# RWKV-7 block-triangular inverse: the V product of each doubling step merged into one pass over two PSUM banks, with operand placement and semaphore counts reworked

A Trainium2 kernel in raw Bass, reviewed for correctness before it was run.

## The reference

~~~python
import math
import jax, jax.numpy as jnp
from jax import lax
import numpy as np
D_MODEL = 1024
BATCH = 1
SEQ = 256
DEPTH = 2
MEM_LEN = 256
XA_HEADS = 4
XA_HEAD_DIM = D_MODEL // XA_HEADS
D_FF = 256 * ((8 * D_MODEL // 3 + 255) // 256)
BRANCH_W = D_MODEL // 2
S5_GROUP = 16
S5_GROUPS = BRANCH_W // S5_GROUP
S5_STATE = 64
LRU_HEADS = 8
LRU_HEAD_DIM = BRANCH_W // LRU_HEADS
LRU_CONV = 4
LRU_C = 8.0
RW_HEAD_DIM = 64
RW_HEADS = BRANCH_W // RW_HEAD_DIM
RW_DECAY_RANK = 64
RW_A_RANK = 64
RW_GATE_RANK = 128
RW_COLS = 3 * BRANCH_W + RW_DECAY_RANK + RW_A_RANK + RW_GATE_RANK
N_BRANCH = 3
IN_COLS = BRANCH_W + 2 * BRANCH_W + RW_COLS + N_BRANCH * D_MODEL
IN_SPLITS = [BRANCH_W, 2 * BRANCH_W, 3 * BRANCH_W, 3 * BRANCH_W + RW_COLS]
RW_SPLITS = [BRANCH_W, 2 * BRANCH_W, 3 * BRANCH_W, 3 * BRANCH_W + RW_DECAY_RANK,
             3 * BRANCH_W + RW_DECAY_RANK + RW_A_RANK]
ALPHA = (2 * DEPTH) ** 0.25
BETA = (8 * DEPTH) ** -0.25
LN_EPS = 1e-5
RW_GN_EPS = 64e-5
kernel_name = "hybrid_s5_rglru_rwkv7_deepnorm_trunk"
F32 = jnp.float32
def layer_norm(x, g, b):
    xf = x.astype(F32)
    mu = jnp.mean(xf, -1, keepdims=True)
    var = jnp.mean(jnp.square(xf - mu), -1, keepdims=True)
    return ((xf - mu) * lax.rsqrt(var + LN_EPS) * g + b).astype(x.dtype)
def swiglu(x, wg, wu, wd):
    return (jax.nn.silu(x @ wg) * (x @ wu)) @ wd
def _lin_op(e1, e2):
    a1, b1 = e1
    a2, b2 = e2
    return a1 * a2, a2 * b1 + b2
def token_shift(z):
    return jnp.pad(z, ((0, 0), (1, 0), (0, 0)))[:, :-1]
def s5_branch(u, lam_re, lam_im, log_dt, b_re, b_im, c_re, c_im, d, glu_w1, glu_w2):
    bsz, seq, _ = u.shape
    uf = u.astype(F32).reshape(bsz, seq, S5_GROUPS, S5_GROUP)
    lam = lax.complex(lam_re.astype(F32), lam_im.astype(F32))
    dt = jnp.exp(log_dt.astype(F32))[:, None]
    lam_bar = jnp.exp(lam * dt)
    b_mat = lax.complex(b_re.astype(F32), b_im.astype(F32))
    c_mat = lax.complex(c_re.astype(F32), c_im.astype(F32))
    b_bar = ((lam_bar - 1.0) / lam)[..., None] * b_mat
    bu = jnp.einsum('bsgc,gpc->bsgp', uf.astype(jnp.complex64), b_bar)
    a_el = jnp.broadcast_to(lam_bar, (1, seq, S5_GROUPS, S5_STATE))
    _, states = lax.associative_scan(_lin_op, (a_el, bu), axis=1)
    y = jnp.real(jnp.einsum('bsgp,gcp->bsgc', states, c_mat))
    y = y + d.astype(F32).reshape(S5_GROUPS, S5_GROUP) * uf
    y = jax.nn.gelu(y.reshape(bsz, seq, BRANCH_W)).astype(u.dtype)
    return (y @ glu_w1) * jax.nn.sigmoid(y @ glu_w2)
def causal_depthwise_conv(x, w, b):
    ch = x.shape[-1]
    out = lax.conv_general_dilated(
        x, w[:, None, :].astype(x.dtype), window_strides=(1,), padding=[(LRU_CONV - 1, 0)],
        dimension_numbers=('NWC', 'WIO', 'NWC'), feature_group_count=ch)
    return out + b
def rglru_branch(zx, zy, conv_w, conv_b, wa, ba, wx, bx, lam, w_out):
    bsz, seq, _ = zx.shape
    xc = causal_depthwise_conv(zx, conv_w, conv_b)
    xh = xc.reshape(bsz, seq, LRU_HEADS, LRU_HEAD_DIM)
    gate_r = jax.nn.sigmoid((jnp.einsum('bshi,hij->bshj', xh, wa).reshape(bsz, seq, BRANCH_W) + ba).astype(F32))
    gate_i = jax.nn.sigmoid((jnp.einsum('bshi,hij->bshj', xh, wx).reshape(bsz, seq, BRANCH_W) + bx).astype(F32))
    log_a = -LRU_C * gate_r * jax.nn.softplus(-lam.astype(F32))
    a = jnp.exp(log_a)
    mult = jnp.sqrt(-jnp.expm1(2.0 * log_a))
    b_in = mult * gate_i * xc.astype(F32)
    _, h = lax.associative_scan(_lin_op, (a, b_in), axis=1)
    y = (h * jax.nn.gelu(zy.astype(F32))).astype(zx.dtype)
    return y @ w_out
def rwkv7_scan(r, w, k, v, a, b):
    bsz, _, h, n = r.shape
    def step(state, inp):
        r_t, w_t, k_t, v_t, a_t, b_t = inp
        sa = jnp.einsum('bhvk,bhk->bhv', state, a_t)
        state = (state * w_t[:, :, None, :] + sa[..., None] * b_t[:, :, None, :]
                 + v_t[..., None] * k_t[:, :, None, :])
        return state, jnp.einsum('bhvk,bhk->bhv', state, r_t)
    xs = tuple(jnp.moveaxis(t, 1, 0) for t in (r, w, k, v, a, b))
    _, ys = lax.scan(step, jnp.zeros((bsz, h, n, n), F32), xs)
    return jnp.moveaxis(ys, 0, 1)
def rwkv7_branch(z, mu, w0, w_up, a0, a_up, g_up, k_k, k_a, r_k, ln_g, ln_b, w_out):
    bsz, seq, _ = z.shape
    z = z + mu * (token_shift(z) - z)
    r, k, v, wd, ad, gd = jnp.split(z, RW_SPLITS, axis=-1)
    w_log = -jax.nn.softplus(-(w0 + jnp.tanh(wd) @ w_up).astype(F32)) - 0.5
    decay = jnp.exp(-jnp.exp(w_log))
    a = jax.nn.sigmoid((a0 + ad @ a_up).astype(F32))
    g = jax.nn.sigmoid(gd) @ g_up
    def heads(t):
        return t.astype(F32).reshape(bsz, seq, RW_HEADS, RW_HEAD_DIM)
    kk = heads(k * k_k)
    kk = kk * lax.rsqrt(jnp.sum(kk * kk, -1, keepdims=True) + 1e-12)
    k = k.astype(F32) * (1.0 + (a - 1.0) * k_a)
    rh, kh, vh, ah, wh = heads(r), heads(k), heads(v), heads(a), heads(decay)
    y = rwkv7_scan(rh, wh, kh, vh, -kk, kk * ah)
    y_mu = jnp.mean(y, -1, keepdims=True)
    y_var = jnp.mean(jnp.square(y - y_mu), -1, keepdims=True)
    y = ((y - y_mu) * lax.rsqrt(y_var + RW_GN_EPS)).reshape(bsz, seq, BRANCH_W) * ln_g + ln_b
    bonus = jnp.sum(rh * kh * r_k, -1, keepdims=True) * vh
    y = (y + bonus.reshape(bsz, seq, BRANCH_W)) * g
    return y.astype(z.dtype) @ w_out
def cross_attention(x, mem, wq, wkv, wo):
    bsz, seq, _ = x.shape
    q = (x @ wq).reshape(bsz, seq, XA_HEADS, XA_HEAD_DIM)
    k, v = jnp.split(mem @ wkv, 2, axis=-1)
    k = k.reshape(bsz, -1, XA_HEADS, XA_HEAD_DIM)
    v = v.reshape(bsz, -1, XA_HEADS, XA_HEAD_DIM)
    s = jnp.einsum('bshd,bmhd->bhsm', q, k).astype(F32) * (XA_HEAD_DIM ** -0.5)
    p = jax.nn.softmax(s, axis=-1).astype(x.dtype)
    o = jnp.einsum('bhsm,bmhd->bshd', p, v).reshape(bsz, seq, D_MODEL)
    return o @ wo
def setup_inputs(seed: int = 0) -> dict:
    key = jax.random.key(seed)
    ks = iter(jax.random.split(key, 64))
    L, D, F, W = DEPTH, D_MODEL, D_FF, BRANCH_W
    G, P, C = S5_GROUPS, S5_STATE, S5_GROUP
    def nrm(shape, scale):
        return jax.random.normal(next(ks), shape, F32) * scale
    def unif(shape, lo, hi):
        return jax.random.uniform(next(ks), shape, F32, lo, hi)
    def gain(shape):
        return 1.0 + nrm(shape, 0.02)
    lru_s = unif((L, W), 0.9, 0.999) ** (1.0 / LRU_C)
    inp = {}
    inp['x'] = nrm((BATCH, SEQ, D), 1.0)
    inp['mem'] = nrm((BATCH, MEM_LEN, D), 1.0)
    inp['ffn1_wg'] = nrm((L, D, F), D ** -0.5)
    inp['ffn1_wu'] = nrm((L, D, F), D ** -0.5)
    inp['ffn1_wd'] = nrm((L, F, D), BETA * F ** -0.5)
    inp['ln1_g'] = gain((L, D))
    inp['ln1_b'] = nrm((L, D), 0.01)
    inp['w_in'] = nrm((L, D, IN_COLS), D ** -0.5)
    inp['s5_lam_re'] = -0.5 + nrm((L, G, P), 0.01)
    inp['s5_lam_im'] = math.pi * jnp.arange(P, dtype=F32) + nrm((L, G, P), 0.01)
    inp['s5_log_dt'] = unif((L, G), math.log(1e-3), math.log(1e-1))
    inp['s5_b_re'] = nrm((L, G, P, C), (2 * C) ** -0.5)
    inp['s5_b_im'] = nrm((L, G, P, C), (2 * C) ** -0.5)
    inp['s5_c_re'] = nrm((L, G, C, P), (2 * P) ** -0.5)
    inp['s5_c_im'] = nrm((L, G, C, P), (2 * P) ** -0.5)
    inp['s5_d'] = nrm((L, W), 1.0)
    inp['s5_glu_w1'] = nrm((L, W, D), W ** -0.5)
    inp['s5_glu_w2'] = nrm((L, W, D), W ** -0.5)
    inp['lru_conv_w'] = nrm((L, LRU_CONV, W), LRU_CONV ** -0.5)
    inp['lru_conv_b'] = nrm((L, W), 0.01)
    inp['lru_wa'] = nrm((L, LRU_HEADS, LRU_HEAD_DIM, LRU_HEAD_DIM), LRU_HEAD_DIM ** -0.5)
    inp['lru_ba'] = nrm((L, W), 0.01)
    inp['lru_wx'] = nrm((L, LRU_HEADS, LRU_HEAD_DIM, LRU_HEAD_DIM), LRU_HEAD_DIM ** -0.5)
    inp['lru_bx'] = nrm((L, W), 0.01)
    inp['lru_lambda'] = jnp.log(lru_s) - jnp.log1p(-lru_s)
    inp['lru_w_out'] = nrm((L, W, D), W ** -0.5)
    inp['rw_mu'] = unif((L, RW_COLS), 0.0, 1.0)
    inp['rw_w0'] = jnp.linspace(-6.0, -1.0, W, dtype=F32) + nrm((L, W), 0.1)
    inp['rw_w_up'] = nrm((L, RW_DECAY_RANK, W), 0.1 * RW_DECAY_RANK ** -0.5)
    inp['rw_a0'] = nrm((L, W), 0.1)
    inp['rw_a_up'] = nrm((L, RW_A_RANK, W), 0.1 * RW_A_RANK ** -0.5)
    inp['rw_g_up'] = nrm((L, RW_GATE_RANK, W), RW_GATE_RANK ** -0.5)
    inp['rw_k_k'] = 0.85 + nrm((L, W), 0.02)
    inp['rw_k_a'] = gain((L, W))
    inp['rw_r_k'] = nrm((L, RW_HEADS, RW_HEAD_DIM), 0.1)
    inp['rw_ln_g'] = gain((L, W))
    inp['rw_ln_b'] = nrm((L, W), 0.01)
    inp['rw_w_out'] = nrm((L, W, D), W ** -0.5)
    inp['mix_w_out'] = nrm((L, D, D), BETA * D ** -0.5)
    inp['ln2_g'] = gain((L, D))
    inp['ln2_b'] = nrm((L, D), 0.01)
    inp['xa_wq'] = nrm((L, D, D), D ** -0.5)
    inp['xa_wkv'] = nrm((L, D, 2 * D), D ** -0.5)
    inp['xa_wo'] = nrm((L, D, D), BETA * D ** -0.5)
    inp['ln3_g'] = gain((L, D))
    inp['ln3_b'] = nrm((L, D), 0.01)
    inp['ffn2_wg'] = nrm((L, D, F), D ** -0.5)
    inp['ffn2_wu'] = nrm((L, D, F), D ** -0.5)
    inp['ffn2_wd'] = nrm((L, F, D), BETA * F ** -0.5)
    inp['ln4_g'] = gain((L, D))
    inp['ln4_b'] = nrm((L, D), 0.01)
    return inp
def reference(x, mem, ffn1_wg, ffn1_wu, ffn1_wd, ln1_g, ln1_b, w_in,
              s5_lam_re, s5_lam_im, s5_log_dt, s5_b_re, s5_b_im, s5_c_re, s5_c_im, s5_d,
              s5_glu_w1, s5_glu_w2,
              lru_conv_w, lru_conv_b, lru_wa, lru_ba, lru_wx, lru_bx, lru_lambda, lru_w_out,
              rw_mu, rw_w0, rw_w_up, rw_a0, rw_a_up, rw_g_up, rw_k_k, rw_k_a, rw_r_k,
              rw_ln_g, rw_ln_b, rw_w_out,
              mix_w_out, ln2_g, ln2_b,
              xa_wq, xa_wkv, xa_wo, ln3_g, ln3_b,
              ffn2_wg, ffn2_wu, ffn2_wd, ln4_g, ln4_b):
    bsz, seq, _ = x.shape
    for l in range(DEPTH):
        x = layer_norm(ALPHA * x + 0.5 * swiglu(x, ffn1_wg[l], ffn1_wu[l], ffn1_wd[l]), ln1_g[l], ln1_b[l])
        z = x @ w_in[l]
        z_s5, z_lx, z_ly, z_rw, z_gate = jnp.split(z, IN_SPLITS, axis=-1)
        y_s5 = s5_branch(z_s5, s5_lam_re[l], s5_lam_im[l], s5_log_dt[l], s5_b_re[l], s5_b_im[l],
                         s5_c_re[l], s5_c_im[l], s5_d[l], s5_glu_w1[l], s5_glu_w2[l])
        y_lru = rglru_branch(z_lx, z_ly, lru_conv_w[l], lru_conv_b[l], lru_wa[l], lru_ba[l],
                             lru_wx[l], lru_bx[l], lru_lambda[l], lru_w_out[l])
        y_rw = rwkv7_branch(z_rw, rw_mu[l], rw_w0[l], rw_w_up[l], rw_a0[l], rw_a_up[l], rw_g_up[l],
                            rw_k_k[l], rw_k_a[l], rw_r_k[l], rw_ln_g[l], rw_ln_b[l], rw_w_out[l])
        gates = jax.nn.sigmoid(z_gate.reshape(bsz, seq, N_BRANCH, D_MODEL))
        merged = gates[:, :, 0] * y_s5 + gates[:, :, 1] * y_lru + gates[:, :, 2] * y_rw
        x = layer_norm(ALPHA * x + merged @ mix_w_out[l], ln2_g[l], ln2_b[l])
        x = layer_norm(ALPHA * x + cross_attention(x, mem, xa_wq[l], xa_wkv[l], xa_wo[l]), ln3_g[l], ln3_b[l])
        x = layer_norm(ALPHA * x + 0.5 * swiglu(x, ffn2_wg[l], ffn2_wu[l], ffn2_wd[l]), ln4_g[l], ln4_b[l])
    return x
_drawn_inputs = setup_inputs
def setup_inputs(seed=0):
    import zlib
    import numpy as np
    out = dict(_drawn_inputs(seed))
    spreads = {}
    factors = {'ln1_b': 3.478,
     's5_lam_re': 64.0,
     's5_lam_im': 64.0,
     's5_log_dt': 64.0,
     's5_b_re': 64.0,
     's5_b_im': 64.0,
     's5_c_re': 64.0,
     's5_c_im': 64.0,
     'lru_conv_b': 8.0,
     'lru_ba': 200.0,
     'lru_bx': 64.0,
     'rw_w_up': 8.0,
     'rw_a0': 8.0,
     'rw_a_up': 8.0,
     'rw_k_k': 130.291,
     'rw_k_a': 8.0,
     'rw_ln_g': 8.0,
     'rw_ln_b': 35.707,
     'ln2_b': 3.469,
     'ln3_b': 3.683,
     'ln4_b': 3.533}
    for name, (base, spread) in spreads.items():
        noise = np.random.default_rng([zlib.crc32(name.encode()), seed]).standard_normal(out[name].shape)
        drawn = base * np.exp(spread * noise) if base else spread * noise
        out[name] = __import__('jax').numpy.asarray(drawn.astype(out[name].dtype))
    for name, factor in factors.items():
        out[name] = (out[name] * factor).astype(out[name].dtype)
    return out
~~~

## The kernel before

This version passed the check below.

Parts that the change does not touch are left out, as marked.

~~~python
from contextlib import ExitStack
import concourse.bass as bass
import numpy as np
from concourse import mybir
ALU = mybir.AluOpType
ACT = mybir.ActivationFunctionType
AX = mybir.AxisListType
F32 = mybir.dt.float32
F32R = mybir.dt.float32r
P = 128
D = 1024
T = 256
M = 256
L = 2
F = 2816
W = 512
NF = F // P
ND = D // P
NW = W // P
NT = T // P
H = T // 2
NS = 16
C = 64
NC = T // C
NQ = NW * NC
XH = 4
RW0 = 3 * W
RWT = 14
GATE0 = RW0 + RWT * P
ALPHA = (2 * L) ** 0.25
LN_EPS = 1e-5
GN_EPS = 64e-5
RAW = 6
SPLIT = 3
PIECE = 1024
HELD = 4
EDEC = float(np.exp(-0.5))
MAGIC = 1.5 * 2.0 ** 23
TWO_PI = 2.0 * np.pi
PI_A = 6.28125
PI_B = float(np.float32(TWO_PI - PI_A).view(np.uint32) & np.uint32(0xFFFFF000)) and float(
    np.array([np.float32(TWO_PI - PI_A).view(np.uint32) & np.uint32(0xFFFFF000)], np.uint32).view(np.float32)[0])
PI_C = float(TWO_PI - PI_A - PI_B)
ROWS_A = [("lam_re", NS), ("lam_im", NS), ("log_dt", NS), ("s5_d", NW), ("conv_w", 4 * NW), ("conv_b", NW),
          ("ba", NW), ("bx", NW), ("lam", NW), ("mu", RWT), ("w0", NW), ("a0", NW), ("k_k", NW), ("k_a", NW),
          ("r_k", NW), ("gn_g", NW), ("gn_b", NW)]
ROWS_B = [(f"ln{n}_{x}", ND) for n in range(4) for x in "gb"]
CONST = [("ident", P), ("heads", P), ("maskG", P), ("strictT", C), ("off1T", C)] + \
# ... lines 49 to 56 left out
CCOL, NCONST = columns(CONST)
PCOL_A, NA = columns(ROWS_A)
PCOL_B, NB = columns(ROWS_B, P)
# ... lines 60 to 102 left out
BANKS_OF = {"rowsT": 1, "memT": 4, "cT": 2, "bT": 4, "k0": 1, "s5o": 1, "g0": 2, "u0": 2, "g1": 2, "u1": 2, "z": 1, "gate": 1, "w1": 2, "w2": 2,
            "lru": 2, "rw": 2, "k": 1, "v": 1, "q": 1, "attn": 1}
NOT_WEIGHTS = ("attn", "rowsT", "cT", "bT", "k0", "s5o", "memT")
PLAN = plan()
WIDE = ("g0", "u0", "g1", "u1")
PIECES = [(kind, j, m) for kind, j in PLAN if kind not in NOT_WEIGHTS for m in range(2)]
INDEX = {x: n for n, x in enumerate(PIECES)}
PLAIN = ("w1", "w2", "lru", "rw")
POOL_LO = [("g0", 0, 0), ("g1", 0, 0), ("z", 0, 0)]
SPLIT_AT = {}
LO_AT = {}
# ... lines 114 to 118 left out
SPLITS = list(SPLIT_AT)
ROTA = [(x, b) for x in PLAN for b in range(BANKS_OF.get(x[0], 0))]
ROTA_AT = {x: n for n, x in enumerate(ROTA)}
ZORD = [x[1] for x in PLAN if x[0] == "z"]
def trunk(nc, io, consts, out):
    with ExitStack() as ctx:
# ... lines 125 to 135 left out
        def sem(name, n=None):
            s = nc.alloc_semaphore(name)
# ... lines 138 to 173 left out
        HALF_PI, TINY, GNE, NEG_HALF, LNE, ONE, ZERO = (ccol(k) for k in range(7))
# ... lines 175 to 184 left out
        BK = view(reg_a, 4096, NW, NC, 2, C)
# ... lines 186 to 194 left out
        G = view(reg_r, 0, NQ * 2, P)
        BKtok = view(reg_r, 4096, NQ, P)
        SV = view(reg_r, 6144, NC, 8, C)
        memT = [rounded("memT_hi", r_at, 0, ND, M), rounded("memT_lo", r_at, 2048, ND, M)]
# ... lines 199 to 203 left out
        V_AT = 1024 + 8 * (T + 1)
        LX_AT = 1024 + RWT * (T + 1)
# ... lines 206 to 214 left out
        W_ = view(reg_z, 1024, NQ, C)
        Y_ = view(reg_z, 2048, 2, NQ // 2, C)
        V_ = view(reg_z, 3072, 2, NQ // 2, C)
        yT = view(reg_z, 1024, NW, T)
        AR = view(work, 0, NW, NC, 2, C)
# ... lines 220 to 229 left out
        M_ = X_ = view(work, 5120, NQ, C)
# ... lines 231 to 265 left out
        sp8, sp8n, omka, alam = (small_cols(n, NW) for n in ("sp8", "sp8n", "omka", "alam"))
        pC = small_cols("pC", NQ).rearrange("p (t c) -> p t c", t=NW)
        kkn = small_cols("kkn", 2 * NT * NW)
        nmax, rsum, rinv = (small_cols(n, 2 * XH) for n in ("nmax", "rsum", "rinv"))
        assert used[0] <= 512
        banks = [ctx.enter_context(nc.psum_tensor(f"bank{b}", [P, 512], F32)) for b in range(4)]
        upper = ctx.enter_context(nc.psum_tensor("banks4to7", [P, 2048], F32))
# ... lines 273 to 281 left out
        s_pre = nc.alloc_semaphore("identity_loaded")
        s_prex = [nc.alloc_semaphore(f"x_loaded{t}") for t in range(NT)]
        s_cst = nc.alloc_semaphore("constants_loaded")
        s_preT = nc.alloc_semaphore("prologue_turned")
        s_preX = nc.alloc_semaphore("prologue_split")
        s_preA = nc.alloc_semaphore("prologue_act")
        s_preD = nc.alloc_semaphore("prologue_dve")
        s_zero = nc.alloc_semaphore("zeros_written")
        s_last = [nc.alloc_semaphore(f"last_norm_done{t}") for t in range(NT)]
        s_out = nc.alloc_semaphore("output_stored")
# ... lines 292 to 360 left out
        s_dec = sem("rwkv_decay_sums", 1)
        s_exp = sem("rwkv_exponentials", 3)
        s_rk = sem("rwkv_rk", 1)
        s_rks = sem("rwkv_rk_scaled", 4)
        s_bon = sem("rwkv_bonus_sums", 1)
        s_ops = sem("rwkv_operands", 1)
        s_tok = sem("rwkv_turned", 2)
        s_toke = sem("rwkv_turned_evac_act", 4)
        s_tokv = sem("rwkv_turned_evac_dve", 4)
        s_G = sem("rwkv_G", 4)
        s_Ge = sem("rwkv_G_masked", 8)
        s_N = sem("rwkv_N", 5)
        s_Nb = sem("rwkv_N_masked", 6)
        s_Me = sem("rwkv_N_unit_diagonal", 1)
        s_Wi = sem("rwkv_W_unit_diagonal", 1)
        s_Vi = sem("rwkv_V_unit_diagonal", 1)
        s_Y = sem("rwkv_Y", 10)
        s_Ye = sem("rwkv_Y_masked", 10)
        s_W = sem("rwkv_W_product", 8)
        s_Wa = sem("rwkv_W_evac_act", 4)
        s_Wd = sem("rwkv_W_evac_dve", 4)
        s_V = sem("rwkv_V_product", 18)
        s_Va = sem("rwkv_V_evac_act", 9)
        s_Vd = sem("rwkv_V_evac_dve", 9)
        s_U = sem("rwkv_U", 4)
        s_Ue = sem("rwkv_U_evac", 8)
        s_Sa = sem("rwkv_Sa", 4)
        s_Sae = sem("rwkv_Sa_evac", 4)
        s_Sn = sem("rwkv_state_product", 3)
        s_S = sem("rwkv_state", 3)
        s_y = sem("rwkv_y", 4)
        s_ye = sem("rwkv_y_evac", 8)
        s_mean = sem("rwkv_mean", 1)
        s_yc = sem("rwkv_centred", 1)
        s_ysq = sem("rwkv_centred_squared", 1)
        s_var = sem("rwkv_variance", 1)
        s_gnr = sem("rwkv_std", 1)
        s_yrw = sem("rwkv_gated", 1)
        s_gact = sem("gates_activated", 12)
        s_glu = sem("glu_sigmoid", 4)
        s_m = sem("merged_banks_read", 12)
        s_acc = sem("token_banks_multiplied", 12)
        s_bonr = sem("rwkv_bonus_read", 1)
        s_dtx = sem("log_dt_rows_spread", 1)
        s_zz = sem("row_zeros_written", 2)
# ... lines 406 to 485 left out
        def split_index(kind, j, m=1, ahead=0, l=None, further=True):
            i = min(SPLIT_AT[number(kind, j, m, l)] + ahead, len(SPLITS) - 1)
            if further and i + 1 < len(SPLITS) and SPLITS[i + 1] == SPLITS[i] + 1:
                i += 1
            return i
# ... lines 491 to 577 left out
        def _(pe):
# ... lines 579 to 593 left out
            def mm3(o, a, b, first, last, **kw):
                mm(o, a[0], b[0], start=first, stop=False, **kw)
                mm(o, a[0], b[1], start=False, stop=False, **kw)
                return mm(o, a[1], b[0], start=False, stop=last, **kw)
            def half_chunk(kind, j, m, src, ready=None):
                if kind in PLAIN:
                    n = number(kind, j, m)
# ... lines 601 to 617 left out
                else:
# ... lines 619 to 622 left out
                    for i, k in enumerate(range(ND) if kind == "k" else (4, 5, 0, 1, 6, 7, 2, 3)):
                        if ready is not None and i % 2 == 0:
                            ready(k // 2)
                        last = mm3(o[:, m * T:(m + 1) * T], [x[:, k, :] for x in w], [x[:, k, :] for x in src],
# ... lines 627 to 674 left out
            def token_last(kind, j, src):
                ws = [take(kind, j, m) for m in range(2)]
                for t in range(NT):
                    for h in range(2):
                        for m, w in enumerate(ws):
                            last = mm3(banks[4 + 2 * t + h][:, :], [x[:, held(kind, j) + m, t * P:(t + 1) * P] for x in src],
                                       [x[:, 0, 512 * h:512 * (h + 1)] for x in w], False, m == 1)
                            if t == 1 and h == 1:
                                last.then_inc(s_piece, 1)
                            elif m == 1:
                                last.then_inc(s_acc, 1)
            def ffn(i):
                for kind, j in ffn_items(i):
                    if kind[0] in "gu":
                        if kind == "g0" and j == 0 and layer[0] == 0:
                            first_chunk(kind, j, None)
                            pe.wait_ge(s_cst, 16)
                        elif kind[0] == "g" and j == 0:
                            first_chunk(kind, j, 2 if i else -1)
                        else:
# ... lines 695 to 704 left out
                    else:
                        if j == 0 and (i or layer[0]):
                            pe.wait_ge(*at(s_lny, 3 * NT * i))
                        pe.wait_ge(*at(s_hl, i * (NF // 2) + j + 1))
# ... lines 709 to 733 left out
            def s5_k0():
                o = claim("k0", 0)
                for t in range(NW):
                    for i in range(2):
                        for q in range(4):
                            c = slice(32 * q, 32 * q + 32)
                            last = mm(o[c, 32 * t:32 * t + 32], b_bd[i][:, t, c], view(cT, 512 * i, NW, P)[:, t, c],
                                      start=(t == 0 and i == 0), stop=(i == 1), skip_group_check=True)
                last.then_inc(s_k0, 1)
            pe.wait_ge(s_pre, 16)
# ... lines 744 to 753 left out
            for l in range(L):
# ... lines 755 to 764 left out
                def s5_in(t):
# ... lines 766 to 771 left out
                    for i in range(2):
                        for j, w in enumerate((bT1, bT)):
                            for q in range(4):
                                r = slice(32 * q, 32 * q + 32)
                                last = mm(banks[4 + q][:, H * i:H * i + H], view(w, 512 * i, NW, P)[r, t, :],
                                          zu2[r, t, :, j], start=(j == 0), stop=(j == 1))
                                if i == 1 and j == 1 and q >= 2:
                                    last.then_inc(s_bu, 1)
                def s5_out(t):
# ... lines 781 to 838 left out
                last.then_inc(s_ss, 1)
                half_chunk("gate", 1, 0, xT)
                for t in range(NW):
                    last = mm(bank(6 + t // 2, 2, T)[:, t % 2, :], ups[:, W + t * P:W + (t + 1) * P],
                              lora_in[:, 1, :], start=True, stop=True)
                last.then_inc(s_lora, 1)
                half_chunk("gate", 1, 1, xT)
                pe.wait_ge(*at(s_nrr, 1))
                for i in range(NW * NT):
# ... lines 848 to 860 left out
                pe.wait_ge(*at(s_bonr, 1))
                for q in range(NQ):
                    last = nc.tensor.transpose(banks[4 + q // 4][:, (q % 4) * P:(q % 4 + 1) * P],
                                               BK[:, q // NC, q % NC, :, :], ident)
# ... lines 865 to 868 left out
                pe.wait_ge(*at(s_tokv, 2))
                for q in range(NQ):
                    t, c = q // NC, q % NC
                    a = V_AT + t * (T + 1) + 1 + C * c - C
# ... lines 873 to 879 left out
                for g in range(2):
# ... lines 881 to 883 left out
                    last.then_inc(s_lg, 1)
                half_chunk("w1", 1, 0, zu)
                for g in range(4):
                    if g == 0:
                        pe.wait_ge(*at(s_lga, 8))
                    if g == 2:
                        half_chunk("w1", 1, 1, zu)
                    if g >= 2:
                        pe.wait_ge(*at(s_Ge, 2 * (g - 1)))
# ... lines 893 to 902 left out
                pe.wait_ge(*at(s_Ge, 6))
                for q in range(0, NQ, 2):
                    for par, qp in ((0, 0), (1, 1), (0, 1), (1, 0)):
                        last = turned_product(par, q + qp, banks[4 + par][C * qp:C * qp + C, q // 2 * C:q // 2 * C + C])
                last.then_inc(s_N, 1)
                half_chunk("w2", 1, 0, zu)
                pe.wait_ge(*at(s_Ge, 8))
                pe.wait_ge(*at(s_Nb, 2))
                for q in range(NQ):
                    for par in range(2):
                        last = turned_product(par, q, banks[6 - 2 * par + q // 8][C * par:C * par + C,
                                                                                 (q % 8) * C:(q % 8 + 1) * C])
                        if q == NQ - 1:
                            last.then_inc(s_N, 1)
                half_chunk("w2", 1, 1, zu)
                pe.wait_ge(*at(s_Nb, 4))
                for q in range(NQ):
                    for par in range(2):
                        r = slice(C * par, C * par + C)
                        last = mm(banks[6 - 2 * par + q // 8][r, (q % 8) * C:(q % 8 + 1) * C],
                                  AR[r, q // NC, q % NC, 0, :], BK[r, q // NC, q % NC, 0, :], start=True, stop=True)
                        if q == NQ - 1:
                            last.then_inc(s_N, 1)
                gate(4)
                fill = [("gate", 5, xT), ("gate", 6, xT), ("gate", 7, xT), ("lru", 0, ly), ("lru", 1, ly)]
                ORDER = ((0, 0), (1, 1), (0, 1), (1, 0))
                def solve_Y():
                    for k in range(NQ // 2):
                        for par, qp in ORDER:
                            r, q = slice(C * par, C * par + C), 2 * k + qp
                            last = mm(banks[4 + par][C * qp:C * qp + C, k * C:k * C + C], M_[r, q, :], W_[r, q, :],
                                      start=True, stop=True)
                            if k == NQ // 2 - 1 and (par, qp) in ORDER[2:]:
                                last.then_inc(s_Y, 1)
                def solve_W():
                    for k in range(NQ // 2):
                        for par, qp in ORDER:
                            r = slice(C * qp, C * qp + C)
                            last = mm(banks[6 + qp][C * par:C * par + C, k * C:k * C + C], V_[r, par, k, :],
                                      Y_[r, par, k, :], start=True, stop=True)
                            if k == NQ // 2 - 1 and (par, qp) in ORDER[2:]:
                                last.then_inc(s_W, 1)
                def solve_V(par):
                    for k in range(NQ // 2):
                        for qp in range(2):
                            r = slice(C * qp, C * qp + C)
                            last = mm(banks[4 + 2 * par + qp][r, k * C:k * C + C], Y_[r, par, k, :], V_[r, par, k, :],
                                      start=True, stop=True)
                            if k == NQ // 2 - 1:
                                last.then_inc(s_V, 1)
                def solve_last():
                    for k in range(NQ // 2):
                        for par, qp in ORDER:
                            r = slice(C * qp, C * qp + C)
                            last = mm(banks[6 + qp][C * par:C * par + C, k * C:k * C + C], Y_[r, par, k, :],
                                      V_[r, par, k, :], start=True, stop=True)
                            if k == NQ // 2 - 1 and (par, qp) in ORDER[2:]:
                                last.then_inc(s_V, 1)
                for i in range(5):
                    if i == 3:
                        pe.wait_ge(*at(s_yl, NW))
                    if i == 0:
                        pe.wait_ge(*at(s_Me, 1))
                        pe.wait_ge(*at(s_Wi, 1))
                    else:
                        pe.wait_ge(*at(s_Va, 2 * i - 1))
                        pe.wait_ge(*at(s_Vd, 2 * i - 1))
                    solve_Y()
                    kind, j, src = fill[i]
                    half_chunk(kind, j, 0, src)
                    pe.wait_ge(*at(s_Ye, 2 * i + 2))
                    if i == 0:
                        pe.wait_ge(*at(s_Vi, 1))
                    else:
                        pe.wait_ge(*at(s_Va, 2 * i))
                        pe.wait_ge(*at(s_Vd, 2 * i))
                    if i == 4:
                        solve_last()
                        half_chunk(kind, j, 1, src)
                    else:
                        solve_W()
                        solve_V(0)
                        half_chunk(kind, j, 1, src)
                        pe.wait_ge(*at(s_Wa, i + 1))
                        pe.wait_ge(*at(s_Wd, i + 1))
                        solve_V(1)
                pe.wait_ge(*at(s_Va, 9))
                pe.wait_ge(*at(s_Vd, 9))
                for c in range(NC):
                    for h in range(8):
                        t, par = h // 2, h % 2
                        q = t * NC + c
                        r = slice(C * par, C * par + C)
                        last = mm(banks[4 + par][r, t * C:(t + 1) * C], G[:, 2 * q + par, 0:C], SV[:, c, h, :],
                                  start=(t == 0), stop=(c == 0), skip_group_check=True)
                    if c >= 1:
                        pe.wait_ge(*at(s_S, c))
                        for h in range(8):
                            t, par = h // 2, h % 2
                            r = slice(C * par, C * par + C)
                            last = mm(banks[4 + par][r, t * C:(t + 1) * C], AR[r, t, c, 0, :], S0[c % 2][r, t, :],
                                      start=False, stop=True, skip_group_check=True)
                    last.then_inc(s_U, 1)
                    half_chunk("gate", 8 + c, 0, xT)
                    pe.wait_ge(*at(s_Ue, 2 * (c + 1)))
                    for h in range(8):
                        t, par = h // 2, h % 2
                        r = slice(C * par, C * par + C)
                        last = mm(banks[6 + par][0:C, 256 + t * C:256 + (t + 1) * C], X_[r, t * NC + c, :],
                                  Usb[r, t, :], start=True, stop=True)
                    last.then_inc(s_Sa, 1)
                    half_chunk("gate", 8 + c, 1, xT)
                    pe.wait_ge(*at(s_Sae, c + 1))
                    if c < NC - 1:
# ... lines 1017 to 1050 left out
                def memory_values(j):
                    o = claim("v", j)
                    for m in range(2):
                        w = take("v", j, m)
                        for t in range(2):
                            for k in range(ND // 2):
                                last = mm3(o[:, t * 256:(t + 1) * 256],
                                           [x[:, ND // 2 * m + k, t * P:(t + 1) * P] for x in memT],
                                           [x[:, k, :] for x in w], m == 0 and t == 0 and k == 0,
                                           m == 1 and k == ND // 2 - 1, skip_group_check=True)
                        last.then_inc(s_piece, 1)
                by_channel("k", 0, memT, lambda b: pe.wait_ge(*at(s_memTl, b + 1)))
# ... lines 1063 to 1136 left out
        def _(act):
# ... lines 1138 to 1141 left out
            def hi_to(kind, j, m=1, ahead=0, l=None, further=True):
                while hi_at[0] <= split_index(kind, j, m, ahead, l, further):
# ... lines 1144 to 1146 left out
                    loaded(act, SPLITS[i])
                    st.mark(f(hi_flat(i), raw_flat(SPLITS[i]), ACT.Copy), s_hi)
                    hi_at[0] += 1
            def normalise(n, t):
                if t == 1:
                    act.wait_ge(*at(s_lnc, n + 1))
                    act.wait_ge(*at(s_lnr, NT * n + 2))
                    x = xtok[:, 1, 0:512]
                    st.mark(f(x, x, ACT.Copy, scale=rstd[1]), s_lnxa)
                    return
                act.wait_ge(*at(s_lnb, n + 1))
# ... lines 1158 to 1173 left out
            def hidden_hi(i, j):
# ... lines 1175 to 1178 left out
                at_j = held("d", j)
                st.mark(f(hT[0][:, at_j:at_j + 2, :].rearrange("p a t -> p (a t)"), htmp[j % 2], ACT.Copy), s_hh)
            def rotation(q, *piece):
                act.wait_ge(*at(s_rot, 4 * q + 1))
# ... lines 1183 to 1187 left out
            for b in range(2):
                act.wait_ge(s_preT, 3 + b)
                f(xT[0][:, 2 * b:2 * b + 2, :], bank(4 + b, 2, T), ACT.Copy).then_inc(s_preA, 1)
            for l in range(L):
                layer[0] = l
# ... lines 1193 to 1205 left out
                def prep_evac(kind, bs):
                    for b in bs:
                        o = banks[rota(kind, 0, b)][:, :]
                        act.wait_ge(*at(s_bcT, b + 1 + (2 if kind == "bT" else 0)))
                        if kind == "bT":
                            ins = f(view(bT if b < 2 else bT1, 512 * (b % 2), 512), o, ACT.Copy)
                        else:
                            ins = f(view(cT, 512 * b, 512), o, ACT.Copy, scale=-1.0 if b else 1.0)
                            if b == 0:
                                ins = f(cN[0].rearrange("p t c -> p (t c)"), o, ACT.Copy, scale=-1.0)
                        st.mark(ins, s_bce)
                steps = {2: [prep1], 4: [prep2, prep3], 5: [lambda: rotation(0, "u0", 5, 0)],
# ... lines 1218 to 1247 left out
                for j in ZORD:
                    hi_to("z", j, ahead=1)
                    done_chunk(act, "z", j)
                    func = ACT.Gelu_apprx_tanh if j in (4, 5) else ACT.Copy
                    st.mark(f(dst[j], bank(rota("z", j), 2, T), func), s_z)
                    if j == ZORD[10]:
# ... lines 1254 to 1256 left out
                    if j == ZORD[0]:
                        act.wait_ge(*at(s_k0, 1))
                        st.mark(f(k0T.rearrange("p t c -> p (t c)"), banks[rota("k0", 0)][:, 0:P], ACT.Copy), s_bce)
                hi_to("gate", 0)
                act.wait_ge(*at(s_kk, 1))
# ... lines 1262 to 1277 left out
                for t in range(NW):
                    st.mark(f(rk[:, t, :], rk[:, t, :], ACT.Copy, scale=pc("r_k", t)), s_rks)
                act.wait_ge(*at(s_dec, 1))
                st.mark(f(eN, dec, ACT.Exp, scale=EDEC), s_exp)
# ... lines 1282 to 1284 left out
                for h in range(2):
                    st.mark(f(gRW[:, 2 * h:2 * h + 2, :], bank(6 + h, 2, T), ACT.Copy), s_lora_a)
                hi_to("gate", 2)
                hi_to("gate", 3, 0)
# ... lines 1289 to 1300 left out
                for b in range(2):
                    st.mark(f(BKtok[:, 4 * b:4 * b + 4, :], bank(4 + b, 4, P), ACT.Copy), s_toke)
                act.wait_ge(*at(s_tok, 2))
                for b in range(2):
                    st.mark(f(SV[C:P, :, 2 * b:2 * b + 2, :], bank(4 + b, 4, 2, C)[C:P], ACT.Copy), s_toke)
                glu_sigmoid(0)
                hi_to("gate", 4, 0, further=False)
                for g in range(2):
                    act.wait_ge(*at(s_lg, g + 1))
                    for t in range(NW):
                        st.mark(f((a_, gi_)[g][:, t, :], bank(4 + 2 * g + t // 2, 2, T)[:, t % 2, :], ACT.Sigmoid,
                                  bias=pc("bx" if g else "ba", t)), s_lga)
                act.wait_ge(*at(s_lga, 4))
                for t in range(NW):
                    st.mark(f(th_[:, t, :], a_[:, t, :], ACT.Tanh, scale=sp8[:, t:t + 1]), s_lth)
                act.wait_ge(*at(s_lth, 4))
                for t in range(NW):
                    st.mark(f(a_[:, t, :], a_[:, t, :], ACT.Exp, scale=sp8n[:, t:t + 1]), s_lga)
                hi_to("gate", 4)
                act.wait_ge(*at(s_lq, 1))
                st.mark(f(th_, th_, ACT.Sqrt), s_lm)
                glu_sigmoid(1)
                hi_to("gate", 5, 0)
                gate_evac(4)
                for i in range(5):
                    if i < 3:
                        hi_to("gate", 5 + i)
                    if i == 4:
                        act.wait_ge(*at(s_V, 17))
                        st.mark(f(X_[:, 1::2, :], bank(7, 8, C), ACT.Copy), s_Va)
                        break
                    act.wait_ge(*at(s_W, 2 * i + 1))
                    st.mark(f(W_[:, 1::2, :], bank(7, 8, C), ACT.Copy), s_Wa)
                    act.wait_ge(*at(s_V, 4 * i + 1))
                    st.mark(f(V_[0:C, 0], bank(4, 8, C)[0:C], ACT.Copy), s_Va)
                    if i < 2:
                        hi_to("gate", 6 + i, 0)
                    if i < 3:
                        gate_evac(5 + i)
                    act.wait_ge(*at(s_V, 4 * i + 3))
                    st.mark(f(V_[0:C, 1], bank(6, 8, C)[0:C], ACT.Copy), s_Va)
                    if i == 3:
                        hi_to("gate", 8)
                for c in range(NC):
                    hi_to("gate", 8 + c)
                    act.wait_ge(*at(s_Sa, c + 1))
                    for par in range(2):
                        ins = f(SV[0:C, c, par::2, :], bank(6 + par, 2, NW, C)[0:C, 1], ACT.Copy)
                    st.mark(ins, s_Sae)
                    hi_to("gate", 8 + c, ahead=1)
                    gate_evac(8 + c)
                    if c == 0:
                        done_chunk(act, "lru", 1)
                        act.dma_start(memtok, io["mem"][0].rearrange("(t p) d -> p t d", p=P)).then_inc(s_memld, 16)
                    act.wait_ge(*at(s_y, c + 1))
                    for par in range(2):
                        r = slice(C * par, C * par + C)
                        st.mark(f(yT[r, :, C * c:C * c + C], bank(5 - par, 2, NW, C)[r, 1], ACT.Copy), s_ye)
                hi_to("k", 0)
                for b in range(4):
                    act.wait_ge(*at(s_memT, b + 1))
                    st.mark(f(memT[0][:, 2 * b:2 * b + 2, :], bank(rota("memT", 0, b), 2, M), ACT.Copy), s_memTe)
                def k_evac(j):
                    done_chunk(act, "k", j)
                    st.mark(f(kmT[:, 2 * j:2 * j + 2, :], bank(rota("k", j), 2, M), ACT.Copy), s_kv)
                def v_evac(j):
                    done_chunk(act, "v", j)
                    st.mark(f(vm[:, :, 256 * j:256 * j + 256], bank(rota("v", j), 2, 256), ACT.Copy), s_kv)
                def merged_hi(j):
                    act.wait_ge(*at(s_m, 8 + j + 1))
                    st.mark(f(merged_r[0][:, 2 * j:2 * j + 2, :], merged[:, 2 * j:2 * j + 2, :], ACT.Copy), s_mh)
                act.wait_ge(*at(s_yc, 1))
                st.mark(f(wk[1], wk[0], ACT.Square), s_ysq)
# ... lines 1374 to 1412 left out
                def q_evac(j):
                    done_chunk(act, "q", j)
                    st.mark(f(qT[:, 2 * j:2 * j + 2, :], bank(rota("q", j), 2, T), ACT.Copy), s_q)
                def p_evac(h):
                    act.wait_ge(*at(s_pT, h + 1))
                    st.mark(f(attn_pT[:, h, :, :], bank(rota("attn", h), 2, T), ACT.Copy), s_pTe)
                def o_hi(h):
                    act.wait_ge(*at(s_o, h + 1))
                    st.mark(f(oT[0][:, 2 * h:2 * h + 2, :], bank(rota("attn", h), 2, T), ACT.Copy), s_oh)
                hi_to("q", 1, 0)
                q_evac(0)
# ... lines 1424 to 1467 left out
        def _(dve):
# ... lines 1469 to 1480 left out
            def ln(n, kind, j, scale, after, within=(), between=(), halfway=()):
                if n or layer[0]:
                    dve.wait_ge(*at(s_xg, max(4 * n - 2, 0)))
                for t in range(NT):
# ... lines 1485 to 1498 left out
                    if t == 0:
                        for piece in halfway:
                            lo_to(*piece, further=False)
                if not (n == 3 and layer[0] == L - 1):
                    x = xtok[:, 1, 0:512]
                    st.mark(ts(x, x, mv[1][:, 0:1], None, ALU.subtract), s_lnc)
                for piece in within:
                    lo_to(*piece, further=False)
                dve.wait_ge(*at(s_lnr, NT * n + NT))
                if n == 3 and layer[0] == L - 1:
                    st.then(ts(xtok[:, 1, :], xtok[:, 1, :], mv[1][:, 0:1], rstd[1], ALU.subtract, ALU.mult))
                    return
# ... lines 1511 to 1647 left out
            for l in range(L):
# ... lines 1649 to 1667 left out
                def s5_half(t, b, piece):
# ... lines 1669 to 1674 left out
                    st.then(tt(s5m[:, 1], src, sn, ALU.mult), s_fwd)
                    if b == 1 and t >= 2:
                        s5_skip(t - 2)
                    tt(s5w[:, :, 0, :], s5m[:, 0, :, 0, :], s5m[:, 1, :, 1, :], ALU.add)
# ... lines 1679 to 1838 left out
                def masked(name, par):
                    m = const(name)[C * par:C * par + C]
                    return upper[C * par:C * par + C, 1024 - 1024 * par:2048 - 1024 * par]\
                        .rearrange("p (q c) -> p q c", q=NQ), m.unsqueeze(1).to_broadcast([C, NQ, C])
                eye = const("eye2").unsqueeze(1).to_broadcast([P, NQ, C])
                dve.wait_ge(*at(s_N, 1))
                for par in range(2):
                    st.mark(tt(V_[:, par], bank(4 + par, 8, C),
                               const("off1T").unsqueeze(1).to_broadcast([P, NQ // 2, C]), ALU.mult), s_Nb)
                merge(2)
                for par in range(2):
                    dve.wait_ge(*at(s_N, 2 + par))
                    st.mark(tt(M_[C * par:C * par + C], *masked("strictT", par), ALU.mult), s_Nb)
                lo_to("gate", 4, 0, further=False)
                dve.wait_ge(*at(s_Nb, 4))
                st.mark(tt(M_, M_, eye, ALU.add), s_Me)
                lo_to("gate", 4, further=False)
                merge(3)
                for par in range(2):
                    dve.wait_ge(*at(s_N, 4 + par))
                    st.mark(tt(W_[C * par:C * par + C], *masked("off1", par), ALU.mult), s_Nb)
                dve.wait_ge(*at(s_Nb, 6))
                st.then(tt(W_, W_, eye, ALU.add), s_Wi)
                lo_to("gate", 5, 0, further=False)
                V16 = V_.rearrange("p a k c -> p (a k) c")
                st.then(tt(V16, V16, eye, ALU.add), s_Vi)
                dve.wait_ge(*at(s_lm, 1))
                st.then(tt(gi_, gi_, th_, ALU.mult))
                for i in range(5):
                    m = const(f"off{2 << i}").unsqueeze(1).to_broadcast([P, NQ // 2, C])
                    for par in range(2):
                        dve.wait_ge(*at(s_Y, 2 * i + par + 1))
                        st.mark(tt(Y_[:, par], bank(4 + par, 8, C), m, ALU.mult), s_Ye)
                    if i < 3:
                        lo_to("gate", 5 + i, further=False)
                    if i == 4:
                        lo_to("gate", 8, further=False)
                    if i < 2:
                        lru(2 * i)
                        lru(2 * i + 1)
                    if i == 4:
                        dve.wait_ge(*at(s_V, 18))
                        st.mark(v.tensor_copy(X_[:, 0::2, :], bank(6, 8, C)), s_Vd)
                        for k in range(4, 8):
                            merge(k)
                        break
                    dve.wait_ge(*at(s_W, 2 * i + 2))
                    st.mark(v.tensor_copy(W_[:, 0::2, :], bank(6, 8, C)), s_Wd)
                    dve.wait_ge(*at(s_V, 4 * i + 2))
                    st.mark(v.tensor_copy(V_[C:P, 0], bank(5, 8, C)[C:P]), s_Vd)
                    if i < 2:
                        lo_to("gate", 6 + i, 0, further=False)
                    dve.wait_ge(*at(s_V, 4 * i + 4))
                    st.mark(v.tensor_copy(V_[C:P, 1], bank(7, 8, C)[C:P]), s_Vd)
                for c in range(NC):
                    dve.wait_ge(*at(s_U, c + 1))
                    for par in range(2):
                        r = slice(C * par, C * par + C)
                        st.mark(v.tensor_copy(Usb[r], bank(4 + par, 2, NW, C)[r, 0]), s_Ue)
                    lo_to("gate", 8 + c, further=False)
                    if c < NC - 1:
                        dve.wait_ge(*at(s_Sn, c + 1))
                        pcb = pC[:, :, c:c + 1].to_broadcast([P, NW, C])
                        src, new = bank(7, 2, NW, C)[:, 0], S0[(c + 1) % 2]
                        if c:
                            st.then(tt(new, src, S0[c % 2], ALU.add))
                            st.then(tt(new, new, pcb, ALU.mult), s_S)
                        else:
                            st.then(tt(new, src, pcb, ALU.mult), s_S)
                        lo_to("gate", 9 + c, 0, further=False)
                lo_to("k", 0)
                dve.wait_ge(*at(s_mean, 1))
                yc, sd = wk[0], wk[2]
                def mem_lo(b):
                    dve.wait_ge(*at(s_memTe, b + 1))
# ... lines 1914 to 2003 left out
        def _(pool):
# ... lines 2005 to 2009 left out
            def ln(n, first=None):
                final = n == 3 and layer[0] == L - 1
                if first:
                    piece_lo(*first)
# ... lines 2014 to 2099 left out
N_PAR_DMA = len(ROWS_A) + len(ROWS_B)
_INS = ['x', 'mem', 'ffn1_wg', 'ffn1_wu', 'ffn1_wd', 'ln1_g', 'ln1_b', 'w_in', 's5_lam_re', 's5_lam_im', 's5_log_dt',
# ... lines 2102 to 2105 left out
def kernel(**inputs):
# ... lines 2107 to 2110 left out
    for name in _INS:
        a = np.ascontiguousarray(inputs[name])
        arrays[f"in_{name}_dram"] = a
        io[name] = nc.dram_tensor(f"in_{name}_dram", a.shape, mybir.dt.from_np(a.dtype), kind="ExternalInput").ap()
    c = constants()
    arrays["constants_dram"] = c
    consts = nc.dram_tensor("constants_dram", c.shape, F32, kind="ExternalInput").ap()
    out = nc.dram_tensor("out_0_dram", (1, T, D), F32, kind="ExternalOutput").ap()
# ... lines 2119 to 2122 left out
~~~

## The change

The doubling solve computed V in two halves over four PSUM banks, with a wait on the W evacuation between the halves and four half-partition copies out. The new form issues all of V right after W and writes it to banks 4 and 5. For odd-parity heads it lets the output land in the opposite partition half, so each bank can be copied out as one full 128-partition move per engine. Those heads swap places every step. `parity`, `held_V` and the `w` index in `solve_Y` follow the swap, and after an even number of steps everything is back in its original place.

~~~diff
--- before.py
+++ after.py
@@ -378,11 +378,11 @@
         s_Ye = sem("rwkv_Y_masked", 10)
         s_W = sem("rwkv_W_product", 8)
         s_Wa = sem("rwkv_W_evac_act", 4)
         s_Wd = sem("rwkv_W_evac_dve", 4)
-        s_V = sem("rwkv_V_product", 18)
-        s_Va = sem("rwkv_V_evac_act", 9)
-        s_Vd = sem("rwkv_V_evac_dve", 9)
+        s_V = sem("rwkv_V_product", 10)
+        s_Va = sem("rwkv_V_evac_act", 5)
+        s_Vd = sem("rwkv_V_evac_dve", 5)
         s_U = sem("rwkv_U", 4)
         s_Ue = sem("rwkv_U_evac", 8)
         s_Sa = sem("rwkv_Sa", 4)
         s_Sae = sem("rwkv_Sa_evac", 4)
@@ -925,70 +925,68 @@
                             last.then_inc(s_N, 1)
                 gate(4)
                 fill = [("gate", 5, xT), ("gate", 6, xT), ("gate", 7, xT), ("lru", 0, ly), ("lru", 1, ly)]
                 ORDER = ((0, 0), (1, 1), (0, 1), (1, 0))
-                def solve_Y():
+                def parity(par, f, i):
+                    return f ^ (i & 1) if par else f
+                def solve_Y(i):
                     for k in range(NQ // 2):
-                        for par, qp in ORDER:
-                            r, q = slice(C * par, C * par + C), 2 * k + qp
-                            last = mm(banks[4 + par][C * qp:C * qp + C, k * C:k * C + C], M_[r, q, :], W_[r, q, :],
+                        for par, f in ORDER:
+                            r, q = slice(C * par, C * par + C), 2 * k + parity(par, f, i)
+                            w = 2 * k + (parity(par, f, 1) if par and i else f)
+                            last = mm(banks[4 + par][C * f:C * f + C, k * C:k * C + C], M_[r, q, :], W_[r, w, :],
                                       start=True, stop=True)
-                            if k == NQ // 2 - 1 and (par, qp) in ORDER[2:]:
+                            if k == NQ // 2 - 1 and (par, f) in ORDER[2:]:
                                 last.then_inc(s_Y, 1)
-                def solve_W():
+                def held_V(par, f, k, i):
+                    return V_[C * f:C * f + C, (f ^ par) if i else par, k, :]
+                def solve_W(i):
                     for k in range(NQ // 2):
-                        for par, qp in ORDER:
-                            r = slice(C * qp, C * qp + C)
-                            last = mm(banks[6 + qp][C * par:C * par + C, k * C:k * C + C], V_[r, par, k, :],
-                                      Y_[r, par, k, :], start=True, stop=True)
-                            if k == NQ // 2 - 1 and (par, qp) in ORDER[2:]:
+                        for par, f in ORDER:
+                            last = mm(banks[6 + f][C * par:C * par + C, k * C:k * C + C], held_V(par, f, k, i),
+                                      Y_[C * f:C * f + C, par, k, :], start=True, stop=True)
+                            if k == NQ // 2 - 1 and (par, f) in ORDER[2:]:
                                 last.then_inc(s_W, 1)
-                def solve_V(par):
+                def solve_V(i):
                     for k in range(NQ // 2):
-                        for qp in range(2):
-                            r = slice(C * qp, C * qp + C)
-                            last = mm(banks[4 + 2 * par + qp][r, k * C:k * C + C], Y_[r, par, k, :], V_[r, par, k, :],
-                                      start=True, stop=True)
-                            if k == NQ // 2 - 1:
+                        for par, f in ORDER:
+                            to = f ^ par
+                            last = mm(banks[4 + f][C * to:C * to + C, k * C:k * C + C], Y_[C * f:C * f + C, par, k, :],
+                                      held_V(par, f, k, i), start=True, stop=True)
+                            if k == NQ // 2 - 1 and (par, f) in ORDER[2:]:
                                 last.then_inc(s_V, 1)
                 def solve_last():
                     for k in range(NQ // 2):
-                        for par, qp in ORDER:
-                            r = slice(C * qp, C * qp + C)
-                            last = mm(banks[6 + qp][C * par:C * par + C, k * C:k * C + C], Y_[r, par, k, :],
-                                      V_[r, par, k, :], start=True, stop=True)
-                            if k == NQ // 2 - 1 and (par, qp) in ORDER[2:]:
+                        for par, f in ORDER:
+                            last = mm(banks[6 + f][C * par:C * par + C, k * C:k * C + C], Y_[C * f:C * f + C, par, k, :],
+                                      held_V(par, f, k, 4), start=True, stop=True)
+                            if k == NQ // 2 - 1 and (par, f) in ORDER[2:]:
                                 last.then_inc(s_V, 1)
                 for i in range(5):
                     if i == 3:
                         pe.wait_ge(*at(s_yl, NW))
                     if i == 0:
                         pe.wait_ge(*at(s_Me, 1))
                         pe.wait_ge(*at(s_Wi, 1))
                     else:
-                        pe.wait_ge(*at(s_Va, 2 * i - 1))
-                        pe.wait_ge(*at(s_Vd, 2 * i - 1))
-                    solve_Y()
+                        pe.wait_ge(*at(s_Wa, i))
+                        pe.wait_ge(*at(s_Wd, i))
+                        pe.wait_ge(*at(s_Va, i))
+                        pe.wait_ge(*at(s_Vd, i))
+                    solve_Y(i)
                     kind, j, src = fill[i]
                     half_chunk(kind, j, 0, src)
                     pe.wait_ge(*at(s_Ye, 2 * i + 2))
                     if i == 0:
                         pe.wait_ge(*at(s_Vi, 1))
-                    else:
-                        pe.wait_ge(*at(s_Va, 2 * i))
-                        pe.wait_ge(*at(s_Vd, 2 * i))
                     if i == 4:
                         solve_last()
-                        half_chunk(kind, j, 1, src)
                     else:
-                        solve_W()
-                        solve_V(0)
-                        half_chunk(kind, j, 1, src)
-                        pe.wait_ge(*at(s_Wa, i + 1))
-                        pe.wait_ge(*at(s_Wd, i + 1))
-                        solve_V(1)
-                pe.wait_ge(*at(s_Va, 9))
-                pe.wait_ge(*at(s_Vd, 9))
+                        solve_W(i)
+                        solve_V(i)
+                    half_chunk(kind, j, 1, src)
+                pe.wait_ge(*at(s_Va, 5))
+                pe.wait_ge(*at(s_Vd, 5))
                 for c in range(NC):
                     for h in range(8):
                         t, par = h // 2, h % 2
                         q = t * NC + c
@@ -1325,21 +1323,19 @@
                 for i in range(5):
                     if i < 3:
                         hi_to("gate", 5 + i)
                     if i == 4:
-                        act.wait_ge(*at(s_V, 17))
+                        act.wait_ge(*at(s_V, 9))
                         st.mark(f(X_[:, 1::2, :], bank(7, 8, C), ACT.Copy), s_Va)
                         break
                     act.wait_ge(*at(s_W, 2 * i + 1))
                     st.mark(f(W_[:, 1::2, :], bank(7, 8, C), ACT.Copy), s_Wa)
-                    act.wait_ge(*at(s_V, 4 * i + 1))
-                    st.mark(f(V_[0:C, 0], bank(4, 8, C)[0:C], ACT.Copy), s_Va)
+                    act.wait_ge(*at(s_V, 2 * i + 2))
+                    st.mark(f(V_[:, 1], bank(5, 8, C), ACT.Copy), s_Va)
                     if i < 2:
                         hi_to("gate", 6 + i, 0)
                     if i < 3:
                         gate_evac(5 + i)
-                    act.wait_ge(*at(s_V, 4 * i + 3))
-                    st.mark(f(V_[0:C, 1], bank(6, 8, C)[0:C], ACT.Copy), s_Va)
                     if i == 3:
                         hi_to("gate", 8)
                 for c in range(NC):
                     hi_to("gate", 8 + c)
@@ -1876,21 +1872,19 @@
                     if i < 2:
                         lru(2 * i)
                         lru(2 * i + 1)
                     if i == 4:
-                        dve.wait_ge(*at(s_V, 18))
+                        dve.wait_ge(*at(s_V, 10))
                         st.mark(v.tensor_copy(X_[:, 0::2, :], bank(6, 8, C)), s_Vd)
                         for k in range(4, 8):
                             merge(k)
                         break
                     dve.wait_ge(*at(s_W, 2 * i + 2))
                     st.mark(v.tensor_copy(W_[:, 0::2, :], bank(6, 8, C)), s_Wd)
-                    dve.wait_ge(*at(s_V, 4 * i + 2))
-                    st.mark(v.tensor_copy(V_[C:P, 0], bank(5, 8, C)[C:P]), s_Vd)
+                    dve.wait_ge(*at(s_V, 2 * i + 2))
+                    st.mark(v.tensor_copy(V_[:, 0], bank(4, 8, C)), s_Vd)
                     if i < 2:
                         lo_to("gate", 6 + i, 0, further=False)
-                    dve.wait_ge(*at(s_V, 4 * i + 4))
-                    st.mark(v.tensor_copy(V_[C:P, 1], bank(7, 8, C)[C:P]), s_Vd)
                 for c in range(NC):
                     dve.wait_ge(*at(s_U, c + 1))
                     for par in range(2):
                         r = slice(C * par, C * par + C)
~~~

## The check

The check is the build for the chip, then a run in the instruction-level simulator with its race detector on. The run must end, and the outputs must be finite and agree with the reference within bounds. The ways it can end:

A. it passes
B. a data race: two accesses to the same memory (SBUF, PSUM or DRAM) that nothing orders, a PSUM bank conflict among them
C. a semaphore race: a wait that different increments can meet, or an increment or clear that is not ordered with a wait and can change what the wait sees
D. deadlock or hang: instructions wait on each other for ever, whether the build finds the cycle, the simulator stops, or the run times out
E. NaN or inf turns up in an output or on the way
F. wrong values: finite, but they differ from the reference by more than the check allows
G. a read of memory that was never written or still holds another tile's data, or an access out of bounds
H. the build refuses the kernel: no space, an operand or instruction that the hardware rules do not allow, or a check of the builder such as low-precision accumulation
I. the chip stops the program with an error

## The review, before the run

**Placement of V.** `solve_V` writes (par, f) to bank `4 + f`, half `to = f ^ par`. ACT copies bank 5 to `V_[:, 1]` and DVE copies bank 4 to `V_[:, 0]`, so half h, slot s holds head parity `h ^ s` from old position s. `held_V` for i ≥ 1 reads half f, slot `f ^ par`. That gives parity `f ^ f ^ par = par` and old position `f ^ par`. Odd heads therefore flip position once per step, which is `f ^ (i & 1)` in `parity`. At i = 0 the slot is `par`, matching the masked `V_[:, par]` that DVE writes beforehand.

**Placement of Y and W.** `solve_Y(i)` takes `M_` at the true index `2k + parity(par, f, i)`, because M never moves. W from step i-1 sits at `2k + f'` with true index `f' ^ ((i-1) & 1)` for odd heads. Equating the two gives `f' = f ^ 1`, which is the code's `parity(par, f, 1)`. At i = 0 it is plain f. Y lands in half f, slot par, matching `Y_[C * f:C * f + C, par, k, :]`. The mask depends only on i, and earlier code already applied it to both halves alike.

**Last step.** At i = 4 parity is even, so `banks[6 + f]` holds true position f, and the strided `X_` copies are right.

**PE bank rules.** In `solve_V` bank 4 is written only from row half 0 and bank 5 only from row half 1. Two row tiles never share a bank and quadrant. Both halves and all eight 64-column blocks of each bank are written before the full copies. Every matmul is `start=True, stop=True`, so nothing accumulates across the clears.

**Counts.** `s_V` gets 2 per step for four steps plus 2, which is 10. `s_Va` and `s_Vd` get 4 + 1 = 5 each. Both V copies wait for `2 * i + 2`, after the last V matmul. The X copies wait for 9, where (0,1) finishes bank 7, and for 10, where (1,0) finishes bank 6. PE waits for 5 and 5 before the chunk loop. `s_Wa` and `s_Wd` remain 4, and PE now waits for i of each before `solve_Y(i)`.

**Reuse.**
- Banks 4 and 5: Y is read before `solve_V(i)` through `s_Ye` at `2 * i + 2`. V is read before `solve_Y(i+1)` through `s_Va` and `s_Vd`.
- Banks 6 and 7: the W copies of step i-1 are covered by the moved `s_Wa`/`s_Wd` waits before `solve_W(i)`.
- `V_` is overwritten only after `s_V` reaches `2 * i + 2`, when `solve_W` and `solve_V` have both read it. PE completes in order.
- `W_` is overwritten after `s_W`, hence after `solve_Y(i)`.
- `Y_` is rewritten after `s_Y` of the next step, hence after `solve_V(i)`.
- `X_` aliases `M_`; the last M read is `solve_Y(4)`, which precedes `s_V` = 9.

**Deadlock.** PE now does W, V and then the second half chunk. ACT's `gate_evac(5 + i)` waits for that half chunk. The half chunk needs the high part, which ACT has made by the top of its trip, and the low part that DVE makes before its `s_W` wait. Neither depends on something later. `hi_to("gate", 8)` at i = 3 may now run before `half_chunk("lru", 0, 1)`. The split slots it reuses belonged to gates 6 and 7, finished by trip 2. With the visible piece order, the raw slot for a one-ahead gate 9 piece belongs to lru 0 half 0, which PE finished before `solve_W(3)`. PE also has its `s_Wa` and `s_Va` marks by then and can go on regardless.

**Numerics.** The products and masks are the same, only placed elsewhere. No new dtype or partition offset appears, and shapes remain 64×64.

**Least trust.** The excerpt hides many lines. A wait on `s_V`, `s_Va` or `s_Vd` with an old count in the pool code or another hidden place could hang. All visible uses are consistent. Next is the odd-head bookkeeping, which the algebra above closes.

Chances: A 0.91, B 0.03, C 0.01, D 0.02, E 0.005, F 0.015, G 0.003, H 0.005, I 0.002.

Forecast: A

## The result

The version passed the check. It also gave the right result on a Trainium2 chip.

## An earlier try

An earlier version of this change failed with a data race:

~~~text
RaceCondition: Single-core race (core 0)
WRITE(region_z_56) without proper synchronization with prior op READ(region_z_56) which is PE instruction #2551, but this WRITE is only synchronized with PE instructions through #2550.
Prior Instruction I-3973 :  PE Matmult out=[dt.float32@banks4to7_set+131520:[[2048, 64], [1, 64]]] in=[dt.float32@region_z_56_set+4032:[[6688, 64], [1, 64]], dt.float32@region_z_56_set+3008:[[6688, 64], [1, 64]]] start_tensor_calc=True stop_tensor_calc=True tile_size=(64, 64) tile_position=(0, 64)  update:S[rwkv_V_product]++1
Current Instruction I-13564 : ACT Activation wait:S[rwkv_V_product]>=1 out=[dt.float32@region_z_56_set+3584:[[6688, 128], [1, 512]]] in=[dt.float32@banks4to7_set+512:[[2048, 128], [1, 512]], 0, 1, 0] func=ActivationFunctionType.Copy  update:S[rwkv_V_evac_act]++1
~~~

From that version to this one:

~~~diff
--- before.py
+++ after.py
@@ -1323,19 +1323,19 @@
                 for i in range(5):
                     if i < 3:
                         hi_to("gate", 5 + i)
                     if i == 4:
                         act.wait_ge(*at(s_V, 9))
                         st.mark(f(X_[:, 1::2, :], bank(7, 8, C), ACT.Copy), s_Va)
                         break
                     act.wait_ge(*at(s_W, 2 * i + 1))
                     st.mark(f(W_[:, 1::2, :], bank(7, 8, C), ACT.Copy), s_Wa)
-                    act.wait_ge(*at(s_V, 2 * i + 1))
+                    act.wait_ge(*at(s_V, 2 * i + 2))
                     st.mark(f(V_[:, 1], bank(5, 8, C), ACT.Copy), s_Va)
                     if i < 2:
                         hi_to("gate", 6 + i, 0)
                     if i < 3:
                         gate_evac(5 + i)
                     if i == 3:
                         hi_to("gate", 8)
                 for c in range(NC):
                     hi_to("gate", 8 + c)
~~~

## Which parts matter

Each of these was run through the same check:

- the change without its part at lines 382 to 384 (from `s_V = sem("rwkv_V_product", 18)`) of the kernel before: deadlocked ("DeadlockException: Deadlock detected! / simulate(): machine quiescent with 18 timeline(s) still parked — deadlock: /   core 0 I-14689: parked on SemWait { wait: SyncWait { sync_type: semaphore, id: 208, ant_name: Some("rwkv_V_product"), wait_mode: sem_ge_imm, wait_value: Some(20), wait_reg: None }, receive_overhead_ns: 8 }")

## Why

**Overwriting `V_` slot 1.** This is the riskiest place, and the earlier try decides it. In `solve_V` the last `k` issues (0,0), (1,1), (0,1), (1,0), and the last two of these each increment `s_V`. Bank 5 is complete at the first increment, since (1,1) and (0,1) are its only writers. A wait for `2 * i + 1` is therefore enough to read bank 5.

It is not enough to write `V_[:, 1]`. The product still to come, (par, f) = (1, 0), reads half 0 of slot 1: `held_V` gives slot `par` = 1 at i = 0, and `f ^ par` = 1 later.

The report shows exactly this. `V_` starts at column 3072, so slot 1 starts at 3584 and its block k = 7 at 4032. The PE instruction reads `region_z_56_set+4032`. Its other input at 3008 is `Y_[.., 1, 7, :]`, and its output offset 131520 = 64·2048 + 448 is half 1 of bank 4. That is (1, 0) at k = 7. The ACT write starts at 3584 and waits only for 1. The version that passed differs by one line, `act.wait_ge(*at(s_V, 2 * i + 2))`.

**Why odd counts remain legal elsewhere.** ACT still copies W after `2 * i + 1` on `s_W`, and X after 9 on `s_V`. Bank 7 is complete there, and the product still to come does not read the destination. `solve_W` reads `V_` and `Y_`, not `W_`. `solve_last` reads `Y_` and `V_`, not `X_`, which is `M_`.

**Semaphore totals.** Per layer, `s_V` gets 4·2 + 2 = 10, and `s_Va` and `s_Vd` get 4 + 1 = 5 each. These match the new declarations.

With the old 18, 9 and 9 the run deadlocked with a wait on `rwkv_V_product` for 20. The body of `at` is left out. If it adds the declared count per layer, 20 = 18 + 2 is trip 0 of the second layer, where the true count is 10 + 2 = 12. On ACT and DVE that wait stands before the copies into `V_`. On PE the next V products stand after `solve_Y(1)`, behind the waits on `s_Va` and `s_Vd` that those copies mark. So the copies wait for products that wait for the copies.

**Odd-head bookkeeping.** Output goes to bank `4 + f`, half `f ^ par`, and `held_V` reads half f, slot `f ^ par`. Odd heads thus change places once per step. M never moves, hence `parity(par, f, i)`. W lags by one step, hence `parity(par, f, 1)`. Writing `parity(par, f, i)` for `w` would still be right at i = 1. At i = 2 it would pair M with the W of the neighbouring chunk: finite, same shapes, wrong values (not run). Four swaps come before `solve_last`, so the strided copies into `X_` find the original order.

**Banks.** `s_Ye` at `2 * i + 2` puts the Y reads of banks 4 and 5 before V overwrites them. `s_Va` and `s_Vd` at i put the V reads before `solve_Y(i)`. `s_Wa` and `s_Wd` at i put the W reads of banks 6 and 7 before `solve_W(i)`.

**Not settled.** No run shows whether the moved `s_Wa` and `s_Wd` waits are needed beside the later `s_Va` and `s_Vd` ones. Nor was any part of the index bookkeeping removed by itself.

## On a chip

This version also gave the right result on a Trainium2 chip. The check counts a PSUM bank conflict among its races, but nothing printed says whether that covers two row tiles of the PE: the Trainium skill's "PSUM — Partial Sum Buffer" says that two TensorE writes from different row tiles into one bank and quadrant at the same time raise an error or, at one or two columns, give silently wrong sums. By the code, `solve_Y` and `solve_V` each write bank 4 only from partitions 0 to 63 and bank 5 only from 64 to 127; no timing is shown.

## The review in hindsight

The forecast was right. The deciding step is "`V_` is overwritten only after `s_V` reaches `2 * i + 2`, when `solve_W` and `solve_V` have both read it." It treats the copy as a write to `V_` as well as a read of the bank, which is the distinction the earlier try got wrong. The review did not say that `2 * i + 1` would already cover the bank read, so it does not show how narrow this place is. It put its least trust in left-out lines and in the index algebra instead.

The sum of 10, 5 and 5 was also worked out, and the run with the old declarations confirms that these totals matter.

One step rests on left-out lines: "With the visible piece order, the raw slot for a one-ahead gate 9 piece belongs to lru 0 half 0". The body of `plan()`, the lines before `SPLITS = list(SPLIT_AT)` and the code that assigns raw slots are left out, so the slot cannot be confirmed from the printed lines. The sentence after it carries the argument: in trip 3 ACT's marks on `s_Wa` and `s_Va` stand before `hi_to("gate", 8)`.

## What to carry to other kernels

When a result is copied back over an operand of the product that made it, check two things for the wait: the last write of the bank being read, and the last read of the buffer being overwritten. The earlier try met the first and raced on the second, by one matmul. When the number of increments per layer changes, change the declared total with it and add it up again; here a stale total deadlocked the run.
